# A change to a kernel

A Trainium2 kernel in Tile. Each change is traced through the code before it is run; then its result is given, and at the end why.

## The inputs

From the reference program:

~~~python
D_MODEL = 1024
BATCH = 1
SEQ = 2048
DEPTH = 1
N_HEADS_ATTN = 8
HEAD_DIM = 64
ATTN_WIDTH = N_HEADS_ATTN * HEAD_DIM
IDX_HEADS = 8
IDX_DIM = 32
TOPK_MAX = 256
Q_BLOCK = 128
CONV_WIDTH = D_MODEL - ATTN_WIDTH
CONV_GROUPS = 8
CONV_K = 3
MIX_WIDTH = ATTN_WIDTH + CONV_WIDTH
ROPE_THETA = 500000.0
ROPE_DIM = HEAD_DIM // 4
D_FF = ((-(-8 * D_MODEL // 3)) + 255) // 256 * 256
DEEPNORM_ALPHA = (2.0 * DEPTH) ** 0.25
DEEPNORM_BETA = (8.0 * DEPTH) ** -0.25
EPS = 1e-5
NEG_INF = -1e30
IN_SPLITS = (ATTN_WIDTH, HEAD_DIM, HEAD_DIM, IDX_HEADS * IDX_DIM, IDX_DIM, IDX_HEADS,
             CONV_WIDTH, CONV_WIDTH, CONV_WIDTH)
IN_COLS = sum(IN_SPLITS)
kernel_name = "hymba_dsa_shortconv_deepnorm_adaln"
_drawn_inputs = setup_inputs
def setup_inputs(seed: int = 0) -> dict:
    key = jax.random.key(seed)
    ks = jax.random.split(key, 17)
    n = jax.random.normal
    f32 = jnp.float32
    L = DEPTH
    return {
        "x": n(ks[0], (BATCH, SEQ, D_MODEL), f32),
        "c": n(ks[1], (BATCH, D_MODEL), f32),
        "w_ada": n(ks[2], (L, D_MODEL, 6 * D_MODEL), f32) * (D_MODEL ** -0.5),
        "b_ada": n(ks[3], (L, 6 * D_MODEL), f32) * 0.02,
        "w_in": n(ks[4], (L, D_MODEL, IN_COLS), f32) * (D_MODEL ** -0.5),
        "conv_w": n(ks[5], (L, CONV_K, CONV_WIDTH), f32) * (CONV_K ** -0.5),
        "attn_norm_g": 1.0 + 0.1 * n(ks[6], (L, ATTN_WIDTH), f32),
        "conv_norm_g": 1.0 + 0.1 * n(ks[7], (L, CONV_WIDTH), f32),
        "w_out": n(ks[8], (L, MIX_WIDTH, D_MODEL), f32) * (MIX_WIDTH ** -0.5) * DEEPNORM_BETA,
        "ln1_g": 1.0 + 0.1 * n(ks[9], (L, D_MODEL), f32),
        "ln1_b": 0.02 * n(ks[10], (L, D_MODEL), f32),
        "w_gate": n(ks[11], (L, D_MODEL, D_FF), f32) * (D_MODEL ** -0.5),
        "w_up": n(ks[12], (L, D_MODEL, D_FF), f32) * (D_MODEL ** -0.5),
        "w_down": n(ks[13], (L, D_FF, D_MODEL), f32) * (D_FF ** -0.5) * DEEPNORM_BETA,
        "ln2_g": 1.0 + 0.1 * n(ks[14], (L, D_MODEL), f32),
        "ln2_b": 0.02 * n(ks[15], (L, D_MODEL), f32),
    }
def setup_inputs(seed=0):
    import zlib
    import numpy as np
    out = dict(_drawn_inputs(seed))
    spreads = {}
    factors = {'conv_norm_g': 2.842, 'ln1_b': 2.831, 'ln2_b': 2.878, 'attn_norm_g': 2.959}
    for name, (base, spread) in spreads.items():
        noise = np.random.default_rng([zlib.crc32(name.encode()), seed]).standard_normal(out[name].shape)
        drawn = base * np.exp(spread * noise) if base else spread * noise
        out[name] = __import__('jax').numpy.asarray(drawn.astype(out[name].dtype))
    for name, factor in factors.items():
        out[name] = (out[name] * factor).astype(out[name].dtype)
    return out
~~~

## The kernel

This version passes the check below. Parts that the changes do not touch are left out, as marked.

~~~python
import math
from contextlib import ExitStack
from statistics import NormalDist
import numpy as np
import concourse.bass as bass
import concourse.tile as tile
from concourse import mybir
from concourse._compat import with_exitstack
F32 = mybir.dt.float32
F16 = mybir.dt.float16
BF16 = mybir.dt.bfloat16
I32 = mybir.dt.int32
# ... lines 13 to 15 left out
PSUM = bass.MemoryType.PSUM
DRAM = bass.MemoryType.DRAM
P = 128
D = 1024
S = 2048
NB = S // P
KT = D // P
NCH = 4
CH = 512
H = 8
DH = 64
# ... lines 27 to 30 left out
NF = DFF // P
NP = NF // 2
HM = (1, 2, 6, 5, 7, 3, 4)
# ... lines 34 to 37 left out
WS = 64.0
SS2 = 2.0 ** 80
WI_SCALE = float(np.float32(IH ** -0.5 * ID ** -0.5)) * SS2
# ... lines 41 to 46 stand in the diff
BG0 = 0
# ... lines 48 to 54 stand in the diff
def MDMA(nc): return nc.gpsimd.dma_start
LASTG = [(10, 1)]
VP = []
def GDMA(nc): return nc.sync.dma_start
MB = 4
PB = 5
# ... lines 61 to 81 left out
C_ID = 0
C_BLK = 128
C_MASK = 256
# ... lines 85 to 90 left out
C_IOTA = C_EXP + NB
C_DELTA = C_IOTA + 8
C_END = C_DELTA + 8
def constants():
# ... lines 95 to 97 left out
    t[:, C_BLK:C_BLK + P] = (p[:, None] // DH == p[None, :] // DH) / DH
    t[:, C_MASK:C_MASK + P] = np.where(p[None, :] > p[:, None], NEG, 0.0)
    inv = (500000.0 ** (-(np.arange(0, 16, 2) / 16))).astype(np.float32)
    ang = (np.arange(S, dtype=np.float32)[:, None] * inv[None, :]).astype(np.float64)
# ... lines 102 to 110 left out
            t[r, C_Z + b] = z
            t[r, C_SL + b] = 1.0 / (n * nd.pdf(z))
            t[r, C_N + b] = n
# ... lines 114 to 120 stand in the diff
def ties():
    return np.broadcast_to(-(np.arange(S) + 1).astype(np.float16), (P, S)).copy()
def rsqrt(V, pool, dst, src, eps):
    n = dst.shape[1]
# ... lines 125 to 128 left out
    V.tensor_scalar(v, src, eps, None, op0=ALU.add)
    V.tensor_scalar(i, v.bitcast(I32), 1, None, op0=ALU.logical_shift_right)
# ... lines 131 to 133 left out
        V.tensor_tensor(a, y, y, op=ALU.mult)
        V.tensor_tensor(a, a, v, op=ALU.mult)
        V.scalar_tensor_tensor(dst if k == 2 else y, a, 1.5, y, op0=ALU.add, op1=ALU.mult)
@with_exitstack
def body(ctx: ExitStack, tc: tile.TileContext, A, out, dbg=None, force=False):
    nc = tc.nc
    V, S_, G, T = nc.vector, nc.scalar, nc.gpsimd, nc.tensor
    dma = nc.sync.dma_start
    dbg = dbg or {}
    def dram(name, shape, dt):
        pool = ctx.enter_context(tc.tile_pool(name="d_" + name, bufs=1, space=DRAM))
        return pool.tile(shape, dt, name=name)
    qi_d = [dram(f"qi_d{b}", [P, IH * P], F16) for b in range(NB)]
    q_d = [dram(f"q_d{b}", [P, H * P], F16) for b in range(NB)]
# ... lines 148 to 150 left out
    xn_d = [dram(f"xn_d{b}", [P, D], F32) for b in range(NB)]
    h2_d = [dram(f"h2_d{b}", [P, KT * P], F32) for b in range(NB)]
    t_d = {m: dram(f"t_d{m}", [P, 2, 4, CH], F16) for m in HM[3:]}
    g_d2 = [{m: dram(f"gg_d{g}_{m}", [P, 4, NP, 2, P], F16) for m in HM} for g in range(2)]
    cp = ctx.enter_context(tc.tile_pool(name="cp", bufs=1))
    attn = ctx.enter_context(ExitStack())
    kp = attn.enter_context(tc.tile_pool(name="kp", bufs=1))
    ct = kp.tile([P, C_END], F32, name="ct")
    ident = ct[:, C_ID:C_ID + P]
    ident16 = cp.tile([P, P], F16, name="ident16")
    ones = cp.tile([P, P], F32, name="ones")
    G.memset(ones, 1.0)
    epst = cp.tile([P, 1], F32, name="epst")
    G.memset(epst, EPS)
    pp = cp.tile([P, 92], F32, name="pp")
    dma(pp, A["perpart"])
# ... lines 167 to 170 left out
    g_d = [dram(f"g_d{i}", [P, D], F32) for i in range(2)]
    k1T = kp.tile([P, S], F16, name="k1T")
    k2T = kp.tile([72, S], F16, name="k2T")
# ... lines 174 to 181 stand in the diff
    def tbank():
        return psf.tile([P, 1024], F16, tag="b", name="tb", bufs=4)
    p1 = ExitStack()
    wp = p1.enter_context(tc.tile_pool(name="wp", bufs=1))
    start = ExitStack()
    rp0 = start.enter_context(tc.tile_pool(name="rp0", bufs=1, side="right"))
    def raw(n, name):
        return rp0.tile([P, n], F32, tag="raw", name=name, bufs=RAW0)
    def split_w(dst_hi, dst_lo, w):
        S_.activation(dst_hi, w, AF.Copy, scale=WS)
        V.scalar_tensor_tensor(dst_lo, w, WS, dst_hi, op0=ALU.mult, op1=ALU.subtract)
    w1h = wp.tile([P, KT, G1N], F16, name="w1h")
    w1l = wp.tile([P, KT, G1N], F16, name="w1l")
    def load_w1(ks):
        for k in ks:
            r = raw(G1N, f"w1r{k}")
            dma(r, A["w1"][k * P:(k + 1) * P, 0:G1N])
# ... lines 199 to 202 left out
    V.tensor_scalar(th, th, 1.0, None, op0=ALU.add)
    V.reciprocal(th, th)
    V.tensor_tensor(ca, th, cc, op=ALU.mult)
    def ada_acc(j, hh):
        acc = rp0.tile([P, CH], F32, tag="ada", name=f"ada{j}{hh}", bufs=2)
        for kt in range(KT):
            w = raw(CH, f"wa{j}{hh}_{kt}")
            dma(w, A["w_ada"][kt * P:(kt + 1) * P, j * D + hh * CH:j * D + (hh + 1) * CH])
            if kt == 0:
                V.tensor_scalar(acc, w, ca[:, 0:1], 0.0, op0=ALU.mult, op1=ALU.add)
            else:
                V.scalar_tensor_tensor(acc, w, ca[:, kt:kt + 1], acc, op0=ALU.mult, op1=ALU.add)
# ... lines 215 to 219 left out
    def ada_rest():
        for j in (3, 4, 2, 5):
            for hh in range(2):
                cs = slice(j * D + hh * CH, j * D + (hh + 1) * CH)
                acc = vp.tile([P, CH], F32, tag="ada", name=f"ada{j}{hh}", bufs=1)
                for kt in range(KT):
                    w = vp.tile([P, CH], F32, tag="cr", name="wa", bufs=3)
                    dma(w, A["w_ada"][kt * P:(kt + 1) * P, cs])
                    if kt == 0:
                        G.tensor_scalar(acc, w, ca[:, 0:1], 0.0, op0=ALU.mult, op1=ALU.add)
                    else:
                        G.tensor_scalar(w, w, ca[:, kt:kt + 1], 0.0, op0=ALU.mult, op1=ALU.add)
                        G.tensor_tensor(acc, acc, w, op=ALU.add)
                    if kt % 2:
# ... lines 234 to 238 left out
                else:
                    bb = vp.tile([P, CH], F32, tag="cr", name=f"adab{j}{hh}", bufs=3)
                    dma(bb, A["b_ada"][0:1, cs].broadcast_to([P, CH]))
                    T.matmul(ps, ones, acc, start=True, stop=True)
                    V.tensor_tensor(bb, ps, bb, op=ALU.add)
                    dma(g_d[j == 5][:, hh * CH:(hh + 1) * CH], bb)
# ... lines 245 to 250 left out
    def new_h(c):
        return [hp.tile([P, KT, CH], F16, name=f"{x}{c}") for x in ("hi", "lo")]
    def make_h(c):
        hi, lo = new_h(c)
        for k in range(KT):
            r = wp.tile([P, CH], F32, tag="xr", name=f"xr{c}_{k}", bufs=XR)
            dma(r, A["xT"][k * P:(k + 1) * P, c * CH:(c + 1) * CH])
            modulate(r, k)
# ... lines 259 to 264 stand in the diff
        load_w1(ks)
        for j, dst in ((0, sh1[hh]), (1, sc1[hh])):
            pa = psf.tile([P, 1024], F32, tag="x", name="pa", bufs=2)
            ada_col(pa, ada_acc(j, hh), j, hh * 4, 4, dst, float(j))
        for k in ks:
            r = raw(CH, f"xr0_{k}")
            dma(r, A["xT"][k * P:(k + 1) * P, 0:CH])
            modulate(r, k)
            hi, lo = hts[0]
            S_.activation(hi[:, k], r, AF.Copy)
            (V if k % 2 else G).tensor_tensor(lo[:, k], r, hi[:, k], op=ALU.subtract)
# ... lines 276 to 281 stand in the diff
            for a, b in ((hi, wh), (hi, wl), (lo, wh)):
                T.matmul(ps, a[:, k, tsl], b[:, k, wsl], start=n == 0, stop=n == 3 * KT - 1)
                n += 1
    start.close()
    tks = ExitStack()
    tk = tks.enter_context(tc.tile_pool(name="tk", bufs=1, side="right", reuse_waits="tile"))
    tb_ = front.enter_context(tc.tile_pool(name="tb_", bufs=1, side="right", reuse_waits="tile"))
    tie = tb_.tile([P, S], F16, name="tie")
    dma(tie, A["ties"])
    kiT = tb_.tile([P, S], F16, name="kiT")
    wis = tb_.tile([P, NB, IH], F32, name="wis")
    def rope(E, pool, t16, nh, b):
        cosb = ct[:, C_ROPE_C + b * 16:C_ROPE_C + (b + 1) * 16].unsqueeze(1).broadcast_to([P, nh, 16])
        sinb = ct[:, C_ROPE_S + b * 16:C_ROPE_S + (b + 1) * 16].unsqueeze(1).broadcast_to([P, nh, 16])
# ... lines 296 to 299 left out
        E.tensor_tensor(t16[:, :, 0:8], ra[:, :, 0:8], rb[:, :, 8:16], op=ALU.subtract)
        E.tensor_tensor(t16[:, :, 8:16], ra[:, :, 8:16], rb[:, :, 0:8], op=ALU.add)
    def proj1(b):
        hi, lo = hts[b // 4]
        tsl = slice((b % 4) * P, (b % 4 + 1) * P)
        bsl = slice(b * P, (b + 1) * P)
        ps = bank()
        project(ps[:, 0:G1N], hi, lo, tsl, w1h, w1l, slice(0, G1N))
        t1 = wp.tile([P, G1N], F32, tag="t1", name=f"t1_{b}", bufs=2)
        S_.activation(t1, ps[:, 0:G1N], AF.Copy, scale=1.0 / WS)
        R = t1[:, 0:320].rearrange("p (h d) -> p h d", d=32)
        rope(getattr(nc, ROPE1), wp, R[:, :, 0:16], 10, b)
# ... lines 312 to 314 left out
        kb = R[:, 8:9].broadcast_to([P, 2, ID])
        V.tensor_copy(kd[:, :, 0], kb)
        V.tensor_tensor(kd[:, :, 1], kb, kd[:, :, 0], op=ALU.subtract)
        kk = t1[:, 288:352]
        k1 = ks[:, 128:256].rearrange("p (u d) -> p u d", u=2)
        V.tensor_copy(k1, kk.unsqueeze(1).broadcast_to([P, 2, DH]))
        V.tensor_tensor(ks[:, 256:320], kk, ks[:, 128:192], op=ALU.subtract)
        G.memset(ks[:, 320:328], 1.0)
# ... lines 323 to 325 left out
        for _ in range(SKEW):
# ... lines 327 to 351 left out
        ps = bank()
# ... lines 353 to 366 left out
        ps = psf.tile([P, 1024], F32, tag="x", name="xs", bufs=2)
# ... lines 368 to 391 left out
    def topk(blocks, scs):
# ... lines 393 to 411 left out
        tcur, lo, hi = sm("tc", 2), sm("lo", 2), sm("hi", 2)
# ... lines 413 to 417 left out
        V.tensor_tensor(a, sd, cst(C_Z), op=ALU.mult)
        V.tensor_tensor(t, a, mu, op=ALU.add)
# ... lines 420 to 494 left out
    early = len(GROUPS)
# ... lines 496 to 569 left out
        for _ in range(n):
# ... lines 571 to 579 left out
        live = []
# ... lines 581 to 593 left out
    wqp = p4.enter_context(tc.tile_pool(name="wqp", bufs=1, side="right", reuse_waits="tile"))
# ... lines 595 to 608 left out
    wca = p2.enter_context(tc.tile_pool(name="wca", bufs=1, reuse_waits="tile"))
# ... lines 610 to 618 left out
    qp = p3.enter_context(tc.tile_pool(name="qp", reuse_waits="tile", bufs=1))
    wcs = []
    for i in run_jobs([projq(b, *hts[b // 4]) for b in range(NB)], QPULL):
        if i == 4:
            wcs.append(load_wc(0, wca, lambda: qp.tile([P, CH], F32, tag="qr", name="qr", bufs=3)))
    p3.close()
    p4.close()
    vp = p2.enter_context(tc.tile_pool(name="vp", reuse_waits="tile", bufs=1))
# ... lines 627 to 630 left out
    def conv(c, t, hi, lo, wh, wl):
        pss = []
        for j in (1, 2, 0):
# ... lines 634 to 643 left out
            if j == 2:
                u = cv("u", F32, CH + 2)
                G.tensor_copy(u[:, 0:2], halo[:, t])
                V.scalar_tensor_tensor(u[:, 2:], ps, 1.0 / WS, g, op0=ALU.mult, op1=ALU.mult)
                G.tensor_copy(halo[:, t], u[:, CH:])
# ... lines 649 to 657 left out
        T.matmul(pv, ct[:, C_BLK:C_BLK + P], g, start=True, stop=True)
        S_.activation(g, pv, AF.Ln, bias=epst)
        S_.activation(g, g, AF.Exp, scale=-0.5)
        G.tensor_tensor(y, y, g, op=ALU.mult)
# ... lines 662 to 664 left out
        G.tensor_tensor(m[:, :, 1], y4, m[:, :, 0], op=ALU.subtract)
# ... lines 666 to 668 left out
    for t in range(4):
        for c in range(NCH):
            if c == 1 and t < 3:
                wcs.append(load_wc(t + 1, wca if t % 2 else vp, lambda: vp.tile([P, CH], F32, tag="cr", name="cr", bufs=3)))
            g = conv(c, t, *hts[c], *wcs[t])
            for j in range(3):
                next(g)
                if j == 0 and prev is not None:
                    for _ in prev:
                        pass
                pull(YPULL)
                next(ada, None)
            prev = g
    for _ in prev:
        pass
    for _ in ada:
        pass
# ... lines 686 to 707 stand in the diff
                    wol = ap.tile([P, KT, D], F16, name="wol")
                G.tensor_scalar(r, r, nrmg[:, k:k + 1], 0.0, op0=ALU.mult, op1=ALU.add)
                G.tensor_tensor(r, r, g1b, op=ALU.mult)
                split_w(woh[:, k], wol[:, k], r)
            V.tensor_tensor(sa, ln1g, sc2e, op=ALU.mult)
            V.tensor_tensor(sb, ln1b, sc2e, op=ALU.mult)
            V.tensor_tensor(sb, sb, sh2e, op=ALU.add)
# ... lines 715 to 725 stand in the diff
                if b:
                    G.memset(u[:, 0:P], 0.0)
                G.tensor_copy(u[:, b * P:n_all], u01)
            return qst, q2, u
        def maxima(b, qst, q2, u):
            n_all = (b + 1) * P
            nck = (n_all + 511) // 512
            mp = ap.tile([P, H, 4], F32, tag="mp", name=f"mp{b}", bufs=2)
            for h in range(H):
                for j in range(nck):
                    w = min(512, n_all - j * 512)
                    ps = mbank()
                    T.matmul(ps[:, 0:w], qst[:, h], k1T[:, j * 512:j * 512 + w], start=True, stop=True)
# ... lines 739 to 743 left out
            G.memset(mx[:, 0:64], 0.0)
            if nck > 1:
                V.tensor_reduce(mx[:, 64:72], mp[:, :, 0:nck], axis=AX.X, op=ALU.max)
            else:
# ... lines 748 to 756 stand in the diff
            parts = []
            for g in range(2):
                hs = slice(g * 4, g * 4 + 4)
                pl_ = psa.tile([P, CH], F32, tag="l", name="l", bufs=LB)
# ... lines 761 to 772 stand in the diff
            for h in range(H):
                g, hh = h // 4, h % 4
                ph, pr = parts[g]
                o = po[:, g, hh * 65:hh * 65 + 65]
                lhs = ph[:, hh * P:(hh + 1) * P]
                T.matmul(o, lhs, vst[:, kt, 64:129], start=kt == 0 and hh == 0, stop=False)
# ... lines 779 to 788 stand in the diff
            V.tensor_tensor(ms[:, 1], o3[:, :, 64], o3[:, :, 64], op=ALU.mult)
# ... lines 790 to 796 stand in the diff
            yield
# ... lines 798 to 805 stand in the diff
            yield
            z = ap.tile([P, D], F32, tag="z", name=f"z{b}", bufs=1)
            st = ap.tile([P, 2, 6], F32, tag="st", name=f"st{b}", bufs=2)
            for hh in range(2):
# ... lines 810 to 812 left out
                for k in (4, 5, 6, 7, 0, 1, 2, 3):
                    hi = ah[:, k] if k < 4 else mc[:, k - 4, 0]
                    lo = al[:, k] if k < 4 else mc[:, k - 4, 1]
                    for a, w in ((hi, woh), (hi, wol), (lo, woh)):
# ... lines 817 to 826 left out
            V.tensor_scalar(z, z, mv[:, 0:1], rs, op0=ALU.subtract, op1=ALU.mult)
            dma(xn_d[b], z)
# ... lines 829 to 831 left out
            for hh in range(2):
                ps = mbank()
                for k in range(4):
                    T.transpose(ps[:, k * P:(k + 1) * P], z[:, (hh * 4 + k) * P:(hh * 4 + k + 1) * P], ident)
                for k in range(4):
                    kk = hh * 4 + k
                    S_.activation(h2[:, kk], ps[:, k * P:(k + 1) * P], AF.Identity, scale=sa[:, kk:kk + 1],
                                  bias=sb[:, kk:kk + 1])
                yield
# ... lines 841 to 846 stand in the diff
                    next(job[0])
                    n -= 1
                    job[1] -= 1
                except StopIteration:
                    job[0] = None
        steps = [(p, b, kt) for p, b in enumerate(ORDER) for kt in range(b + 1)]
        held, peaks, tiles_, outs_, mixes = {}, {}, {}, {}, []
        def peak(p):
            if p < NB:
                b = ORDER[p]
                while background is not None and any(b in g for g in LATE) and b not in settled:
                    next(background)
# ... lines 859 to 912 stand in the diff
        for _ in range(FILL[0]):
            next(fill, None)
        advance(mixes[0], TAIL)
        for _ in range(FILL[1]):
            next(fill, None)
        advance(mixes[0], 999)
        for _ in fill:
            pass
# ... lines 921 to 939 stand in the diff
    temps = Ring("t", [P, CH], F32)
    prods = Ring("th", [P, CH], F32)
    outs = Ring("st", [P, 4, 2, P], F16)
    def left(E, a, y, m):
        if m == 6:
            E.tensor_tensor(a[0], a[0], a[2], op=ALU.subtract)
            E.tensor_tensor(y, a[3], a[0], op=ALU.subtract)
            return y
        if m == 5:
            E.tensor_tensor(a[2], a[2], a[3], op=ALU.add)
        if m == 3:
            E.tensor_tensor(a[1], a[1], y, op=ALU.subtract)
        return a[{1: 0, 7: 0, 2: 1, 3: 1, 5: 2, 4: 3}[m]]
    def right(E, b, y, m):
        if m == 7:
            E.tensor_tensor(y, b[3], b[1], op=ALU.subtract)
            return y
        if m == 5:
            E.tensor_tensor(b[1], b[1], b[0], op=ALU.subtract)
        if m == 6:
            E.tensor_tensor(b[0], y, b[0], op=ALU.add)
        if m == 4:
            E.tensor_tensor(b[2], b[2], b[0], op=ALU.subtract)
        return b[{1: 0, 6: 0, 5: 1, 2: 2, 4: 2, 3: 3}[m]]
    RIGHT = (1, 7, 5, 6, 2, 4, 3)
    MATS = ("wg", "wu")
    def raw_w(mat, p, r, hh):
# ... lines 967 to 1000 stand in the diff
            yield
    HT = [{}, {}]
    def prep_h(grp):
        for i in range(4):
            b = []
            for k in range(2):
                for t in range(2):
                    x = raws(f"hr{grp}{i}{t}{k}")
                    dma(x, h2_d[grp * 8 + t * 4 + i][:, k * CH:(k + 1) * CH])
# ... lines 1010 to 1016 stand in the diff
                    hi, lo = o[:, 0], o[:, 1]
# ... lines 1018 to 1024 stand in the diff
    def held_h(pool, grp, ms):
        for m in ms:
            HT[grp][m] = pool.tile([P, 2, 4, 4, P], F16, name=f"h{grp}_{m}")
    fe = [None]
    early_h = [None]
    W0 = {}
    def after_late():
# ... lines 1032 to 1038 stand in the diff
            for _ in late[0]:
                pass
            tks.close()
            fe[0] = ff.enter_context(tc.tile_pool(name="fe", bufs=1, side="right", reuse_waits="tile"))
            for r, n in ((wring, 8), (raws, 6), (sums, 2), (temps, 2), (prods, 1), (outs, 2)):
                r.add(fe[0], n)
            early_h[0] = ff.enter_context(ExitStack())
            pool = early_h[0].enter_context(tc.tile_pool(name="feh", bufs=1, side="right", reuse_waits="tile"))
            held_h(pool, 0, HM[:3])
# ... lines 1048 to 1053 left out
    def gated(dst, y, x):
        if x == 0:
            S_.activation(dst, y, AF.Tanh, scale=0.5 / WS)
# ... lines 1057 to 1075 stand in the diff
        x4 = x.rearrange("p (a t) -> p a t", t=P)
# ... lines 1077 to 1097 stand in the diff
                    V.tensor_tensor(u[x], ps, u[x], op=ALU.add)
                else:
                    y = v[x] if m == 3 else u[x]
                    V.tensor_tensor(y, ps, y, op=ALU.add)
                gated(gm, y, x)
                yield
            if m == 7:
                g[3] = gm
                put_g(p, grp, 4, gm)
            if m == 3:
                g[2] = gm
                y2 = sums(f"yg{grp}{p}")
                for q in (6, 7, 5):
                    put_g(p, grp, q, left(V if (p, grp) in LASTG else G, g, y2, q))
            if m == 4:
                g[1] = gm
                for q in (2, 3):
# ... lines 1115 to 1129 stand in the diff
        V.tensor_reduce(fl, fx, axis=AX.X, op=ALU.add)
        pf = bank_()
        T.matmul(pf[0:1, 0:1], fl, ones[:, 0:1], start=True, stop=True)
        V.tensor_scalar(fi, pf[0:1, 0:1], 1.0 if force else 0.0, 1.0, op0=ALU.add, op1=ALU.min)
        yield from head(bank_)
    tc_ = tks.enter_context(tc.tile_pool(name="tc_", bufs=1, side="right", reuse_waits="tile"))
    late[0] = late_topk(tc_)
    ahead = after_late()
    attention(ahead, at_block, unsettled)
# ... lines 1139 to 1145 stand in the diff
            for _ in head(lambda: ps2.tile([P, CH], F32, tag="f", name="f", bufs=4)):
                pass
    attn.close()
    psb = ctx.enter_context(tc.tile_pool(name="psb", reuse_waits="tile", bufs=1, space=PSUM))
# ... lines 1150 to 1165 stand in the diff
    def wd_slots(R):
        for n in range(24):
            yield R.tile([P, 2, CH], F16, name=f"wdr{n}")
        for n in range(8):
            yield wring(f"wdw{n}")
        for n in range(2):
            yield outs(f"wdt{n}").rearrange("p a x t -> p (a x t)").rearrange("p (x n) -> p x n", x=2)
        n = 0
        while True:
            yield fo[0].tile([P, 2, CH], F16, name=f"wdo{n}")
            n += 1
    def prep_wd():
        R = ff.enter_context(tc.tile_pool(name="fw", bufs=1, side="right", reuse_waits="tile"))
        gpool[0] = R
        slots = wd_slots(R)
        for p in range(NP):
            b = []
            for r in range(2):
                for hh in range(2):
                    x = raws(f"wd{p}_{r}{hh}")
                    dma(x, A["wd"][2 * p + r][:, hh * CH:(hh + 1) * CH])
                    b.append(x)
            y = sums(f"yd{p}")
            for m in RIGHT:
                x = right(V if p in VP else G, b, y, m)
                w = next(slots)
# ... lines 1192 to 1195 left out
    fo = [None]
    gpool = [None]
    pwd = prep_wd()
# ... lines 1199 to 1218 stand in the diff
                    pass
            if p == NP - 1 and grp == 0:
# ... lines 1221 to 1232 stand in the diff
                                 ("l2b", A["ln2_b"], None), ("g2b", g_d[1], None)):
            rows[name] = []
            for hh in range(2):
                t_ = prods("l1g0") if (name, hh) == ("l1g", 0) else fo[0].tile([P, CH], F32, name=f"{name}{hh}")
                dma(t_, src[0:1, hh * CH:(hh + 1) * CH].broadcast_to([P, CH]))
                if scale is not None:
                    V.tensor_scalar(t_, t_, scale, None, op0=ALU.mult)
                rows[name].append(t_)
    def second_norm(b, z, st):
# ... lines 1242 to 1247 left out
        for hh in range(2):
# ... lines 1249 to 1251 left out
            (V if b == NB - 1 else G).tensor_tensor(z[hh], z[hh], rows["l2b"][hh], op=ALU.add)
            dma(out[b * P:(b + 1) * P, ns], z[hh])
    PIECES = ((0, 4), (4, 8), (8, 11))
    def down(q, m, ps, p0, p1_):
        g = gpool[0].tile([P, 4, 2, P], F16, tag="gi", name=f"gi{q}_{m}{p0}", bufs=4)[:, 0:p1_ - p0]
        dma(g, g_d2[q // 4][m][:, q % 4, p0:p1_])
        for p in range(p0, p1_):
            while (HM[-1], p) not in wd_tiles or (HM[-2], p) not in wd_tiles:
                next(pwd)
            for n, (x, y) in enumerate(((0, 0), (0, 1), (1, 0))):
                T.matmul(ps, g[:, p - p0, x], wd_tiles[m, p][:, y], start=p == 0 and n == 0,
                         stop=p == NP - 1 and n == 2)
    for q in range(8):
        blocks = (q // 4 * 8 + q % 4, q // 4 * 8 + q % 4 + 4)
        banks = {}
        if q == 0:
            banks = {m: fbank() for m in HM}
            for piece in PIECES:
                for m in HM:
                    down(q, m, banks[m], *piece)
            load_rows()
        z = [raws(f"z{q}{k}") for k in range(4)]
        u = temps(f"du{q}")
        sts = [fo[0].tile([P, 2, 6], F32, tag="st6", name=f"fst{b}", bufs=3) for b in blocks]
        for m in HM:
# ... lines 1277 to 1289 left out
            if k is not None:
                b, hh = blocks[k // 2], k % 2
                E = V if (q, m) == (7, 4) else G
# ... lines 1293 to 1301 left out
def general_topk(tc, A, s_d, u_d):
    nc = tc.nc
    V, G, dma = nc.vector, nc.gpsimd, nc.sync.dma_start
    with tc.tile_pool(name="gp", bufs=2) as gp:
# ... lines 1306 to 1371 left out
~~~

## The check

Each version is built for the chip and then run in the instruction-level simulator with its race detector on. The run must end, and the outputs must be finite and agree with the reference within bounds. A version can fail by a data race, a semaphore race, a deadlock, NaN or inf, wrong values, a read of memory that it has not written, or a refusal by the build. The simulator fills memory that was never written with NaN and refuses most reads of bytes that still belong to an earlier tile. Tile gives a tile its slot at its first write; tiles of one tag take their slots in the order in which the code first writes them, while other ready work may be reordered; a deadlock over slots is found when the kernel is built. The race detector takes semaphore waits and drains, with what follows from them, as order. Queue order serves between TensorE's matmuls and transposes, except in the row-tile case below; on another engine it does not order a compute instruction's write after an earlier compute instruction's read, whatever the distance. It also counts as data races, when nothing orders them, two engines on one PSUM bank and 32-partition quadrant, reads included; two matmuls from different row tiles of one tiling mode into one bank and quadrant; and two Pool instructions in which different Q7 cores both read or both write the same 16 partitions, the cores being counted from each operand's start partition. A wait on an engine's compute instruction covers its earlier compute instructions. Most reads of SBUF or PSUM bytes last written under another tensor's name are refused, padding included.

## Change 1, to the kernel above

~~~diff
--- before.py
+++ after.py
@@ -41,6 +41,15 @@
 TGT = 252.0
 NITER = 9
 SKEW = 1
+H1V = (7, 5, 6, 4)
+H1G = (3, 2)
+I4S = False
+DVB = ()
+DVK = 0
+PW = PV = PF = PM = None
+BGP = None
+MXP = 400
+QN = 8
 GROUPS = [(2, 3, 4, 5), (6, 7, 8), (9, 10)]
 LATE = [(11, 12, 13), (14, 15)]
 BG = 1
@@ -48,7 +57,7 @@
 TAIL = 10
 HEAD = 2
 FILL = [2, 1]
-ORDER = [2, 4, 7, 0, 10, 1, 9, 3, 8, 5, 6, 11, 12, 13, 14, 15]
+ORDER = [2, 4, 7, 0, 10, 1, 9, 3, 8, 5, 6, 11, 13, 12, 15, 14]
 KEEP = 3
 LAG = 2
 LB = 2
@@ -114,7 +123,7 @@
     t[:, C_EXP:C_EXP + NB] = (np.arange(NB) + 1) * P - TOPK
     t[:, C_IOTA:C_IOTA + 8] = np.arange(1, 9)
     for r in range(8):
-        t[64 + r, C_DELTA + r] = 1.0
+        t[64 + r, C_DELTA + r] = -1.0
     return t
 def bits():
     return np.broadcast_to((1 << np.arange(30, -1, -1)).astype(np.int32), (P, 31)).copy()
@@ -174,8 +183,8 @@
     vst = kp.tile([P, NB, 129], F16, name="vst")
     flag = kp.tile([P, NB], F32, name="flag")
     front = ExitStack()
-    hp = front.enter_context(tc.tile_pool(name="hp", bufs=1))
-    psf = front.enter_context(tc.tile_pool(name="psf", bufs=1, space=PSUM))
+    hp = front.enter_context(tc.tile_pool(reuse_waits="tile", name="hp", bufs=1))
+    psf = front.enter_context(tc.tile_pool(reuse_waits="tile", name="psf", bufs=1, space=PSUM))
     ca = cp.tile([P, KT], F32, name="ca")
     def bank():
         return psf.tile([P, CH], F32, tag="b", name="b", bufs=4)
@@ -259,6 +268,9 @@
             S_.activation(hi[:, k], r, AF.Copy)
             G.tensor_tensor(lo[:, k], r, hi[:, k], op=ALU.subtract)
         return hi, lo
+    i1 = kp.tile([P, P], BF16, name="i1")
+    i4 = i1.unsqueeze(1).broadcast_to([P, 4, P])
+    u01 = kp.tile([P, P], BF16, name="u01")
     hts = [new_h(0)]
     for hh in range(2):
         ks = range(hh * 4, hh * 4 + 4)
@@ -276,6 +288,8 @@
         if hh == 0:
             dma(ct, A["const"])
             V.tensor_copy(ident16, ident)
+            G.tensor_copy(i1, ident)
+            G.tensor_copy(u01, ct[:, C_MASK:C_MASK + P])
     def project(ps, hi, lo, tsl, wh, wl, wsl):
         n = 0
         for k in range(KT):
@@ -686,22 +700,41 @@
     pull(100000)
     p2.close()
     front.close()
-    def attention(background=None, at_block=None, at_end=None):
-        at = ExitStack()
+    class Ring:
+        def __init__(self, tag, shape, dt):
+            self.tag, self.shape, self.dt, self.slots, self.i = tag, shape, dt, [], 0
+        def add(self, pool, n):
+            self.i = len(self.slots)
+            self.slots += [(pool, n)] * n
+        def drop(self, pool):
+            self.slots = [x for x in self.slots if x[0] is not pool]
+            self.i = 0
+        def __call__(self, name):
+            pool, n = self.slots[self.i % len(self.slots)]
+            self.i += 1
+            return pool.tile(self.shape, self.dt, tag=self.tag, name=name, bufs=n)
+    def attention(background=None, at_block=None, at_end=None, slim=False):
+        keep, lag, pb_, look, two, three = (1, 0, 1, 0, 1, 1) if slim else (KEEP, LAG, PB, 2, 2, 3)
+        at, aw = ExitStack(), ExitStack()
         ap = at.enter_context(tc.tile_pool(name="ap", reuse_waits="tile", bufs=1))
+        aq = [None]
+        qsts, q2s, uas = Ring("qst", [P, H, P], F16), Ring("q2", [72, H, P], F16), Ring("ua", [P, S], BF16)
+        for r in (qsts, q2s, uas):
+            r.add(ap, 1)
+        def open_aq():
+            aq[0] = aw.enter_context(tc.tile_pool(name="aq", reuse_waits="tile", bufs=1))
+            if look:
+                for r in (qsts, q2s, uas):
+                    r.add(aq[0], look)
         psa = at.enter_context(tc.tile_pool(name="psa", reuse_waits="tile", bufs=1, space=PSUM))
         psm = at.enter_context(tc.tile_pool(name="psm", reuse_waits="tile", bufs=1, space=PSUM))
         def mbank():
             return psm.tile([P, CH], F32, tag="m", name="m", bufs=MB)
-        i4 = ap.tile([P, 4, P], BF16, name="i4")
-        V.tensor_copy(i4, ident.unsqueeze(1).broadcast_to([P, 4, P]))
-        u01 = ap.tile([P, P], BF16, name="u01")
-        V.tensor_copy(u01, ct[:, C_MASK:C_MASK + P])
         def out_weights():
             g1b = ap.tile([P, D], F32, tag="z", name="g1b", bufs=1)
             dma(g1b, g_d[0])
             for k in range(KT):
-                r = ap.tile([P, D], F32, tag="x", name="wr", bufs=KEEP)
+                r = ap.tile([P, D], F32, tag="x", name="wr", bufs=keep)
                 dma(r, A["w_out"][k * P:(k + 1) * P])
                 if k == 0:
                     woh = ap.tile([P, KT, D], F16, name="woh")
@@ -715,11 +748,11 @@
             return woh, wol
         def loads(b):
             n_all = (b + 1) * P
-            qst = ap.tile([P, H, P], F16, tag="qst", name=f"qst{b}", bufs=3)
+            qst = qsts(f"qst{b}")
             dma(qst.rearrange("p h t -> p (h t)"), q_d[b])
-            q2 = ap.tile([72, H, P], F16, tag="q2", name=f"q2_{b}", bufs=3)
+            q2 = q2s(f"q2_{b}")
             dma(q2[0:64].rearrange("p h t -> p (h t)"), q_d[b][0:64])
-            u = ap.tile([P, S], BF16, tag="ua", name=f"ua{b}", bufs=3)
+            u = uas(f"ua{b}")
             if b >= 2:
                 dma(u[:, 0:n_all], u_d[b - 2])
             else:
@@ -748,9 +781,9 @@
                 V.tensor_copy(mx[:, 64:72], mp[:, :, 0])
             pm = mbank()
             T.transpose(pm[0:72, 0:P], mx, ident)
-            for h in range(H):
-                V.tensor_scalar(q2[64:72, h], pm[64:72, 0:P], ct[64:72, C_DELTA + h:C_DELTA + h + 1], -1.0,
-                                op0=ALU.mult, op1=ALU.mult)
+            for h in range(0, H, QN):
+                V.tensor_tensor(q2[64:72, h:h + QN], pm[64:72, 0:P].unsqueeze(1).broadcast_to([8, QN, P]),
+                                ct[64:72, C_DELTA + h:C_DELTA + h + QN].unsqueeze(2).broadcast_to([8, QN, P]), op=ALU.mult)
             yield
         def weigh(b, kt, qst, q2, u):
             ksl = slice(kt * P, (kt + 1) * P)
@@ -761,12 +794,12 @@
                 T.matmul(pl_, k1T[:, ksl], qst[:, hs], start=True, stop=False)
                 T.matmul(pl_, u[:, ksl], i4, start=False, stop=False)
                 T.matmul(pl_, k2T[:, ksl], q2[:, hs], start=False, stop=True)
-                p32 = ap.tile([P, CH], F32, tag="p32", name="p32", bufs=PB)
-                ph = ap.tile([P, CH], F16, tag="ph", name="ph", bufs=2 * LAG + 2)
-                pr = ap.tile([P, CH], F16, tag="pr", name="pr", bufs=2 * LAG + 2)
+                p32 = aq[0].tile([P, CH], F32, tag="p32", name="p32", bufs=pb_)
+                ph = aq[0].tile([P, CH], F16, tag="ph", name="ph", bufs=2 * lag + 2)
+                pr = aq[0].tile([P, CH], F16, tag="pr", name="pr", bufs=2 * lag + 2)
                 S_.activation(p32, pl_, AF.Exp, scale=DH ** -0.5)
                 S_.activation(ph, p32, AF.Copy)
-                G.tensor_tensor(pr, p32, ph, op=ALU.subtract)
+                (V if g and b in DVB and kt >= DVK else G).tensor_tensor(pr, p32, ph, op=ALU.subtract)
                 parts.append((ph, pr))
             return parts
         def values(b, kt, po, *parts):
@@ -779,10 +812,10 @@
                 T.matmul(o[:, 0:64], lhs, vst[:, kt, 0:64], start=False, stop=False)
                 T.matmul(o, pr[:, hh * P:(hh + 1) * P], vst[:, kt, 64:129], start=False, stop=kt == b and hh == 3)
         def finish(b, po):
-            ov = ap.tile([P, 2, 4, 65], F32, tag="ov", name=f"ov{b}", bufs=2)
+            ov = aq[0].tile([P, 2, 4, 65], F32, tag="ov", name=f"ov{b}", bufs=two)
             S_.activation(ov, po[:, :, 0:260].rearrange("p g (h d) -> p g h d", d=65), AF.Copy)
             o3 = ov.rearrange("p g h d -> p (g h) d")
-            sq = ap.tile([P, H, DH], F32, tag="asq", name=f"asq{b}", bufs=1)
+            sq = aq[0].tile([P, H, DH], F32, tag="asq", name=f"asq{b}", bufs=1)
             V.tensor_tensor(sq, o3[:, :, 0:64], o3[:, :, 0:64], op=ALU.mult)
             ms = ap.tile([P, 2, H], F32, tag="ms", name=f"ms{b}", bufs=2)
             V.tensor_reduce(ms[:, 0], sq, axis=AX.X, op=ALU.add)
@@ -790,7 +823,7 @@
             V.scalar_tensor_tensor(ms[:, 0], ms[:, 1], EPS * DH, ms[:, 0], op0=ALU.mult, op1=ALU.add)
             V.tensor_scalar(ms[:, 1], ms[:, 0], 1.0 / DH, None, op0=ALU.mult)
             rsqrt(V, ap, ms[:, 0], ms[:, 1], 0.0)
-            on = ap.tile([P, H, DH], F32, tag="on", name=f"on{b}", bufs=3)
+            on = ap.tile([P, H, DH], F32, tag="on", name=f"on{b}", bufs=three)
             V.tensor_tensor(on, o3[:, :, 0:64], ms[:, 0].unsqueeze(2).broadcast_to([P, H, DH]), op=ALU.mult)
             return on
         def mix(b, on, x, mc):
@@ -798,8 +831,8 @@
             pt = mbank()
             for k in range(4):
                 T.transpose(pt[:, k * P:(k + 1) * P], on[:, 2 * k:2 * k + 2].rearrange("p h d -> p (h d)"), ident)
-            ah = ap.tile([P, 4, P], F16, tag="ah", name=f"ah{b}", bufs=2)
-            al = ap.tile([P, 4, P], F16, tag="al", name=f"al{b}", bufs=2)
+            ah = ap.tile([P, 4, P], F16, tag="ah", name=f"ah{b}", bufs=two)
+            al = ap.tile([P, 4, P], F16, tag="al", name=f"al{b}", bufs=two)
             p4 = pt.rearrange("p (k t) -> p k t", t=P)
             S_.activation(ah, p4, AF.Copy)
             V.tensor_tensor(al, p4, ah, op=ALU.subtract)
@@ -841,6 +874,14 @@
             dma(h2_d[b], h2.rearrange("p k t -> p (k t)"))
             yield
         MIXN = 15
+        def at_(x):
+            return ExitStack() if x is None else tc.high_priority(offset=x)
+        def urgent(job, n):
+            if MXP is None:
+                advance(job, n)
+            else:
+                with tc.high_priority(offset=MXP):
+                    advance(job, n)
         def advance(job, n):
             while n > 0 and job[0] is not None:
                 try:
@@ -859,54 +900,67 @@
                 held[p] = loads(b)
                 peaks[p] = [maxima(b, *held[p]), H * ((b + 4) // 4) + 1]
         peak(0)
-        advance(peaks[0], 999)
-        peak(1)
+        urgent(peaks[0], 999)
         sa = ap.tile([P, KT], F32, name="sa")
         sb = ap.tile([P, KT], F32, name="sb")
         woh, wol = out_weights()
-        for i in range(len(steps) + LAG):
+        open_aq()
+        if look:
+            peak(1)
+        for i in range(len(steps) + lag):
             if i < len(steps):
                 p, b, kt = steps[i]
                 left = b - kt
                 if kt == 0:
-                    while mixes and mixes[0][2] <= p - KEEP:
+                    while mixes and mixes[0][2] <= p - keep:
                         advance(mixes.pop(0), 999)
-                    peak(p + 2)
-                    advance(peaks.pop(p), 999)
+                    if look or p:
+                        peak(p + look)
+                    urgent(peaks.pop(p), 999)
                     if at_block is not None:
                         at_block(p)
-                    mc = ap.tile([P, 4, 2, P], F16, tag="mc", name=f"mc{b}", bufs=KEEP)
+                    mc = ap.tile([P, 4, 2, P], F16, tag="mc", name=f"mc{b}", bufs=keep)
                     dma(mc, m_d[b // 4][:, b % 4])
-                    x = ap.tile([P, D], F32, tag="x", name=f"x{b}", bufs=KEEP)
+                    x = ap.tile([P, D], F32, tag="x", name=f"x{b}", bufs=keep)
                     dma(x, A["x"][b * P:(b + 1) * P])
                     outs_[p] = x, mc
-                tiles_[i] = weigh(b, kt, *held[p])
-            if i >= LAG:
-                pp_, pb, pk = steps[i - LAG]
+                with at_(PW):
+                    tiles_[i] = weigh(b, kt, *held[p])
+            if i >= lag:
+                pp_, pb, pk = steps[i - lag]
                 if pk == 0:
                     po = psa.tile([P, 2, CH], F32, tag="o", name=f"o{pb}", bufs=1)
-                values(pb, pk, po, *tiles_.pop(i - LAG))
+                with at_(PV):
+                    values(pb, pk, po, *tiles_.pop(i - lag))
                 if pk == pb:
                     held.pop(pp_)
-                    mixes.append([mix(pb, finish(pb, po), *outs_.pop(pp_)), MIXN, pp_])
+                    with at_(PF):
+                        on_ = finish(pb, po)
+                    mixes.append([mix(pb, on_, *outs_.pop(pp_)), MIXN, pp_])
             if i < len(steps):
                 if background is not None and i >= BG0:
                     for _ in range(BG):
-                        next(background, None)
+                        if BGP is None:
+                            next(background, None)
+                        else:
+                            with tc.high_priority(offset=BGP):
+                                next(background, None)
                 near, far = peaks.get(p + 1), peaks.get(p + 2)
                 if near is not None:
                     n = -(-near[1] // max(left - EARLY, 1))
                     if far is not None:
                         n = max(n, -(-(near[1] + far[1]) // max(left + ORDER[p + 1] - EARLY, 1)))
                     k = min(n, near[1]) if near[0] is not None else 0
-                    advance(near, k)
+                    urgent(near, k)
                     if far is not None and n > k:
-                        advance(far, n - k)
+                        urgent(far, n - k)
                 for _ in range(MIXR[min(len(mixes), 3)]):
                     if mixes:
-                        advance(mixes[0], 1)
+                        with at_(PM):
+                            advance(mixes[0], 1)
                         if mixes[0][0] is None:
                             mixes.pop(0)
+        aw.close()
         fill = at_end(mbank) if at_end is not None else iter(())
         while len(mixes) > 1:
             advance(mixes.pop(0), 999)
@@ -921,19 +975,6 @@
         at.close()
     late = [None]
     ff = ctx.enter_context(ExitStack())
-    class Ring:
-        def __init__(self, tag, shape, dt):
-            self.tag, self.shape, self.dt, self.slots, self.i = tag, shape, dt, [], 0
-        def add(self, pool, n):
-            self.i = len(self.slots)
-            self.slots += [(pool, n)] * n
-        def drop(self, pool):
-            self.slots = [x for x in self.slots if x[0] is not pool]
-            self.i = 0
-        def __call__(self, name):
-            pool, n = self.slots[self.i % len(self.slots)]
-            self.i += 1
-            return pool.tile(self.shape, self.dt, tag=self.tag, name=name, bufs=n)
     wring = Ring("w", [P, 2, CH], F16)
     raws = Ring("fr", [P, CH], F32)
     sums = Ring("ws", [P, CH], F32)
@@ -967,34 +1008,24 @@
         t = raws(f"{mat}{p}_{r}{hh}")
         dma(t, A[mat][2 * p + r][:, hh * CH:(hh + 1) * CH])
         return t
-    def prep_w(p, W, ops, early=True):
-        R = {}
+    BLOCKS = ((0, 0), (0, 1), (1, 0), (1, 1))
+    def prep_w(p, W, ops=HM, first=BLOCKS, then={}):
+        R, Y = {}, {}
         def load(r, hh):
             for mat in MATS:
                 R[mat, r, hh] = raw_w(mat, p, r, hh)
-        if early is None:
-            load(0, 1)
-            load(0, 0)
-            load(1, 0)
-        elif early is True:
-            for r, hh in ((0, 0), (0, 1), (1, 0), (1, 1)):
-                load(r, hh)
-        else:
-            for m, r, hh in ((5, 0, 0), (7, 1, 0), (3, 1, 1), (4, 0, 1)):
-                early(m)
-                load(r, hh)
+        for rh in first:
+            load(*rh)
         yield
-        Y = {}
         for m in HM:
-            if m == 6 and early is None:
-                load(1, 1)
+            if m in then:
+                load(*then[m])
             for mat in MATS:
-                if m == 6:
+                if m == 6 and len(ops) > 1:
                     Y[mat] = sums(f"y{mat}{p}")
-                if m not in ops and m != 6:
+                elif m not in ops:
                     continue
-                a = [R.get((mat, r, hh)) for r in range(2) for hh in range(2)]
-                x = left(G, a, Y.get(mat), m)
+                x = left(G, [R.get((mat, *rh)) for rh in BLOCKS], Y.get(mat), m)
                 if m in ops:
                     W[mat, m] = w = wring(f"w{mat}{p}_{m}")
                     split_w(w[:, 0], w[:, 1], x)
@@ -1010,7 +1041,7 @@
                     b.append(x)
             y = sums(f"yh{grp}{i}")
             for m in RIGHT:
-                x = right(G, b, y, m)
+                x = right(V if grp and m in H1V else G, b, y, m)
                 kept = HT[grp].get(m)
                 if kept is None:
                     o = outs(f"ht{grp}{i}_{m}").rearrange("p a x t -> p (a x t)").rearrange("p (x n) -> p x n", x=2)
@@ -1018,7 +1049,7 @@
                 else:
                     hi, lo = (kept[:, z, i].rearrange("p k t -> p (k t)") for z in range(2))
                 S_.activation(hi, x, AF.Copy)
-                V.tensor_tensor(lo, x, hi, op=ALU.subtract)
+                (G if grp and m in H1G else V).tensor_tensor(lo, x, hi, op=ALU.subtract)
                 if kept is None:
                     dma(t_d[m][:, :, i], o)
                 yield
@@ -1032,7 +1063,7 @@
         yield from late[0]
         while fe[0] is None:
             yield
-        yield from prep_w(0, W0, (1, 2, 6, 5), early=None)
+        yield from prep_w(0, W0, (1, 2, 6, 5), ((0, 1), (0, 0), (1, 0)), {6: (1, 1)})
         yield from prep_h(0)
     def at_block(p):
         if p == NB - 3:
@@ -1057,19 +1088,22 @@
             V.scalar_tensor_tensor(dst, dst, 1.0, y, op0=ALU.add, op1=ALU.mult)
         else:
             V.scalar_tensor_tensor(dst, dst, 0.5 / WS / WS, y, op0=ALU.mult, op1=ALU.mult)
-    def hidden1(bank_, W, h, u, g11, space):
-        for m in HM[:3]:
+    def hidden1(bank_, W, h, u, v, g11, space):
+        for m in HM[:4]:
             for x, mat in enumerate(MATS):
                 ps = bank_()
                 multiply(ps, W[mat, m], h[m])
                 if m == 1:
                     S_.activation(u[x], ps, AF.Copy)
                 elif m == 2:
-                    c = space(x)
+                    c = space("c", x)
                     V.tensor_tensor(c, ps, u[x], op=ALU.add)
                     gated(g11, c, x)
+                elif m == 6:
+                    V.tensor_tensor(u[x], ps, u[x], op=ALU.add)
                 else:
-                    V.tensor_tensor(u[x], ps, u[x], op=ALU.add)
+                    v[x] = space("v", x)
+                    V.tensor_tensor(v[x], ps, u[x], op=ALU.add)
                 yield
     def put_g(p, grp, m, x):
         o = outs(f"go{grp}{p}_{m}")
@@ -1077,21 +1111,14 @@
         S_.activation(o[:, :, 0], x4, AF.Copy)
         (V if (p, grp) in LASTG else G).tensor_tensor(o[:, :, 1], x4, o[:, :, 0], op=ALU.subtract)
         GDMA(nc)(g_d2[grp][m][:, :, p], o)
-    def hidden2(bank_, W, h, u, g11, p, grp):
-        v = {}
+    def hidden2(bank_, W, h, u, v, g11, p, grp):
         g = [g11, None, None, None]
         put_g(p, grp, 1, g11)
-        for m in HM[3:]:
-            if m != 5:
-                gm = prods(f"g{grp}{p}_{m}")
+        for m in HM[4:]:
+            gm = prods(f"g{grp}{p}_{m}")
             for x, mat in enumerate(MATS):
                 ps = bank_()
                 multiply(ps, W[mat, m], h[m])
-                if m == 5:
-                    v[x] = temps(f"v{grp}{p}_{x}")
-                    V.tensor_tensor(v[x], ps, u[x], op=ALU.add)
-                    yield
-                    continue
                 if m == 7:
                     y = temps(f"c{grp}{p}_{x}")
                     V.tensor_tensor(y, ps, v[x], op=ALU.add)
@@ -1115,15 +1142,26 @@
                     put_g(p, grp, q, left(V if (p, grp) in LASTG else G, g, y2, q))
     heads = {}
     def head(bank_):
-        if "u" not in heads:
-            heads["u"] = [temps(f"u{x}") for x in range(2)]
-            heads["g"] = prods("g11")
-            heads["x"] = sums("x11")
-        yield from hidden1(bank_, W0, HT[0], heads["u"], heads["g"], lambda x: heads["x"])
+        yield from hidden1(bank_, W0, HT[0], heads["u"], heads["v"], heads["g"],
+                           lambda k, x: heads["x"] if k == "c" else heads["v"][x])
     fi = cp.tile([1, 1], I32, name="fi")
+    few_s = ff.enter_context(ExitStack())
     def unsettled(bank_):
         for _ in ahead:
             pass
+        heads["u"] = [temps(f"u{x}") for x in range(2)]
+        heads["g"] = prods("g11")
+        held_h(early_h[0].enter_context(tc.tile_pool(name="fel", bufs=1, side="right", reuse_waits="tile")), 0, HM[3:])
+        few = few_s.enter_context(tc.tile_pool(name="few", bufs=1, side="right", reuse_waits="tile"))
+        heads["v"] = [few.tile([P, CH], F32, name=f"v{x}") for x in range(2)]
+        wring.add(few, 4)
+        for m in HM[3:]:
+            dma(HT[0][m].rearrange("p x a k t -> p (x a k t)"), t_d[m].rearrange("p x a n -> p (x a n)"))
+        for _ in prep_w(0, W0, (7, 3), ((0, 0), (1, 0), (1, 1)), {3: (0, 1)}):
+            pass
+        heads["x"] = sums("x11")
+        return flags(bank_)
+    def flags(bank_):
         fl = cp.tile([P, 1], F32, name="fl")
         fx = cp.tile([P, NB - 2], F32, name="fx")
         V.tensor_tensor(fx, flag[:, 2:], ct[:, C_EXP + 2:C_EXP + NB], op=ALU.not_equal)
@@ -1139,7 +1177,7 @@
     rv = nc.values_load(fi[0:1, 0:1], min_val=0, max_val=1)
     with tc.If(rv > 0):
         general_topk(tc, A, s_d, u_d)
-        attention()
+        attention(slim=True)
         for _ in prep_h(0):
             pass
         with tc.tile_pool(name="ps2", bufs=1, space=PSUM) as ps2:
@@ -1150,16 +1188,11 @@
     def fbank():
         return psb.tile([P, CH], F32, tag="f", name="f", bufs=8)
     hid = ExitStack()
-    late_h = early_h[0].enter_context(tc.tile_pool(name="fel", bufs=1, side="right", reuse_waits="tile"))
-    held_h(late_h, 0, HM[3:])
     fp = hid.enter_context(tc.tile_pool(name="fp", reuse_waits="tile", bufs=1))
     held_h(fp, 1, HM)
-    extra = ((wring, 6), (raws, 2), (sums, 2), (temps, 6), (prods, 4), (outs, 4))
-    for r, n in extra:
+    for r, n in ((wring, 2), (raws, 2), (sums, 2), (temps, 6), (prods, 4), (outs, 4)):
         r.add(fp, n)
-    def load_t(m):
-        dma(HT[0][m].rearrange("p x a k t -> p (x a k t)"), t_d[m].rearrange("p x a n -> p (x a n)"))
-    for _ in prep_w(0, W0, (7, 3, 4), load_t):
+    for _ in prep_w(0, W0, (4,), ((1, 1),)):
         pass
     Ws = W0
     wd_tiles = {}
@@ -1199,20 +1232,20 @@
     second = prep_h(1)
     for p in range(NP):
         nxt = {}
-        pw = prep_w(p + 1, nxt, HM) if p + 1 < NP else iter(())
+        pw = prep_w(p + 1, nxt) if p + 1 < NP else iter(())
         for grp in range(2):
             if p == 0 and grp == 0:
-                u, g11 = heads["u"], heads["g"]
+                u, v, g11 = heads["u"], heads["v"], heads["g"]
             else:
-                u = [temps(f"u{grp}{p}_{x}") for x in range(2)]
+                u, v = [temps(f"u{grp}{p}_{x}") for x in range(2)], {}
                 g11 = prods(f"g11_{grp}{p}")
-                for i, _ in enumerate(hidden1(fbank, Ws, HT[grp], u, g11, lambda x: temps(f"c11{grp}{p}_{x}"))):
+                for i, _ in enumerate(hidden1(fbank, Ws, HT[grp], u, v, g11, lambda k, x: temps(f"{k}h{grp}{p}_{x}"))):
                     if grp == 1 and i % 2:
                         if i == 1:
                             next(pw, None)
                         next(pw, None)
-            for i, _ in enumerate(hidden2(fbank, Ws, HT[grp], u, g11, p, grp)):
-                if grp == 1 and i % 2:
+            for i, _ in enumerate(hidden2(fbank, Ws, HT[grp], u, v, g11, p, grp)):
+                if grp == 1 and i % 2 and p:
                     next(pw, None)
             if p == 0 and grp == 0:
                 for _ in second:
@@ -1221,12 +1254,17 @@
                 early_h[0].close()
                 for _ in range(24):
                     next(pwd)
+        if p == 0:
+            few_s.close()
+            fq = hid.enter_context(tc.tile_pool(name="fq", reuse_waits="tile", bufs=1))
+            wring.slots[8:12] = [(fq, 4)] * 4
         for _ in pw:
             pass
         Ws = nxt
     hid.close()
-    for r, _ in extra:
+    for r in (wring, raws, sums, temps, prods, outs):
         r.drop(fp)
+        r.drop(fq)
     fo[0] = ctx.enter_context(tc.tile_pool(name="fo", reuse_waits="tile", bufs=1))
     def load_rows():
         for name, src, scale in (("l1g", A["ln1_g"], ALPHA * WS), ("l1b", A["ln1_b"], ALPHA * WS), ("l2g", A["ln2_g"], None),
~~~

### Trace

1. Hunks in order.
- Constants: new tuning names; `ORDER` swaps 12/13 and 14/15; `C_DELTA` diagonal becomes -1.0.
- `hp`, `psf` gain `reuse_waits="tile"`.
- `i1`, `u01` (256 B each) move to `kp`, copied by Pool; `i4` becomes a stride-0 view.
- `Ring` moves up; attention gets `slim`, and a second pool `aq` holding p32, ph, pr, ov, asq and two of three slots of qst/q2/ua.
- `maxima`: eight tensor_scalars become one tensor_tensor.
- `weigh`, `finish`, `mix`: buffer counts by name; `urgent` priorities.
- `prep_w` takes `first`/`then`; `prep_h(1)` mixes V and G.
- m=5 moves from hidden2 to hidden1.
- `unsettled` opens `fel`, `few` and prepares W0 7 and 3.
- `fp` loses four "w" slots; `fq` supplies them after p=0.

2. Does the delta operation keep its value and legality? One trip, h=0, QN=8. Output `q2[64:72, 0:8]` is [8,8,128]; `pm[64:72, 0:P]` is broadcast on the head dim, the ct slice on the token dim. Row 64+r keeps only head r, times -1, which equals the old `mult` by 1 and then by -1. One input is in PSUM, the other in SBUF, which is within the Trainium skill's limit of one PSUM tensor input for VectorE. All start at partition 64. The operation is legal and equal.

3. Are `i1` and `u01` written before they are read? `G.tensor_copy(i1, ident)` and `G.tensor_copy(u01, ct[...])` follow `dma(ct, A["const"])` in the hh==0 trip, in SBUF only, so Pool may do them. Readers come in attention, inside the life of `kp` (`attn.close()` follows the If). The matmul's moving operand `i4` still has shape [P,4,P], over one [P,512] bank.

4. Ring slots in the main attention. `qsts` starts with one `ap` slot, used by peak(0). `open_aq` adds two and sets i=1, so peaks 1 and 2 land in `aq`, peak 3 in `ap` again. At p=1, `peak(3)` reuses the tile of p=0, whose weigh calls are all issued by then. The middle and last trips repeat period 3. No slot is demanded while code written later still needs it.

5. Does the new `ORDER` break the late groups? At p=10 peak(12) asks for b=13 and pulls background until (11,12,13) is settled; p=12 asks for b=15 and pulls (14,15). `at_block` at p=13 then exhausts late and closes `tks`. `p == NB - 3` still finds no later group open.

6. Slim run: keep=1, lag=0, look=0. Peak(0) runs before the loop; at p=0 `if look or p` skips; at p=1 peak(1) loads after `held.pop(pp_)` of p=0, since lag 0 runs values in the same iteration. `mixes[0][2] <= p - keep` drains the mix of p=0 before the new mc and x. ph and pr have 2*0+2=2 buffers for two live parts; p32 one, consumed by ph and pr within each g. After `aw.close()` remaining mixes use `on`, `ah`, `al`, z, all in `ap`. No cycle appears.

7. W0 bookkeeping. The first prep, ops (1,2,6,5), loads (0,1),(0,0),(1,0): six raws; (1,1) comes at m=6, after m=2 freed the two (0,1) tiles. It fills "w" slots 0-7 in `fe`. In `unsettled`, `wring.add(few, 4)` sets i=8; ops (7,3) fill 8-11. There `first` is (0,0),(1,0),(1,1), so a[1] is None; m=6 uses a[0], a[2], a[3] only; m=7 returns a[0]; `{3: (0, 1)}` brings a[1] before `a[1] - y`, with raws already free. Skipping m=5 leaves a[2] unchanged, which neither 7 nor 3 reads afterwards. Then `fp` adds 2, i=12, and op 4 alone needs just a[3]; `elif m not in ops` skips m=6. All fourteen tiles are written.

8. Could p=0's next weights overwrite W0 early, or enter closed `few`? prep_w(1) starts at slot 0. In group 1's hidden1, pulls at i=1 (two), 3, 5, 7 give loads, then m=1, 2, 6, 5: slots 0-7, each after both of that m's multiplies. hidden2 pulls nothing for p=0 (`and p`). Then `few_s.close()`, slots 8:12 become `fq`, and 7, 3, 4 use 8-13. The list is 8 fe + 4 few + 2 fp, so the slice is the right one.

9. m=5 move: hidden1 forms u from 1, adds 6, then v = ps + u; hidden2 adds 7 to v, then 3 to v, 4 to u, as formerly. Temps per group: u 2, c 2, v 2, c 2 = 8, the ring's size. p=0 group 1's v takes slots 0 and 1, heads' u, already consumed by m=4 of group 0. `heads["v"]` lives in `few` until p=0 ends.

10. HT[0] 5, 7, 3, 4: is their source complete? `for _ in ahead` finishes prep_h(0), whose outs go to `t_d`; then the DMAs load `fel`. Tile tracks the DRAM tiles. In the If, prep_h(0) finds `kept` set for every m and writes the held tiles directly; head then recomputes. x11 holds one of two "ws" slots while each yh uses the other.

11. Stack order on the right: fe, feh, fel, few. `few_s.close()` runs after p=0; `early_h[0].close()` runs at `p == NP - 1`, so few leaves first. On the left, `aq` closes before `ap`.

12. Space at attention's end, in bytes. New right pools: fel 4×8192=32768, few 2×2048+4×2048=12288, together 45056. Freed aq: p32 10240, ph and pr 12288, qst 4096, q2 4096, ua 8192, ov 4160, asq 2048, together 45120. It fits by 64 bytes, and i4's move saves more. Slim drops 53280 bytes from ap and aq, more than the 45056 added.

13. Space at p=0. fp: held 57344, w 4096, raws 4096, sums 4096, temps 12288, prods 8192, outs 8192 = 98304. fe: 16384+12288+4096+4096+2048+4096 = 43008. feh 24576, fel 32768, few 12288. Sum 210944; the limit is about 212,800, leaving about 1,900 for cp. Printed cp tiles: ident16 256, ones 512, epst 32, pp 384, ca 32, fl 32, fx 64, fi 32 = 1344. Lines 167-170 and others are left out; the inputs packed in the 92 columns of pp suggest only small tiles remain. The margin is thin but not shown broken. general_topk's `gp` also gets 45056 less room than formerly; its tiles are left out.

14. `prep_h(1)` on mixed engines: V updates b[2] in place at m=4 after G has read it for `lo` at m=2, with no manual edge; Tile draws the semaphores from the accesses. All operands are SBUF from partition 0, so no quadrant or Pool-core mismatch arises.

15. Weighing. No certain fault was found. The riskiest new access is W0's tiles 7 and 3 in `few`, with prep_w(1) reusing that ring; `wring.slots[8:12] = [(fq, 4)] * 4`, after `few_s.close()` and with pulls held back by `and p`, closes it. The remaining doubt is a refusal for space at step 13. The forecast is a pass.

Verdict before the run: it passes the check (chance of passing: 77 in 100).

### Result

The version passed the check.

## Why change 1 passed

A near version deadlocked:

~~~text
DeadlockException: Deadlock detected!
Tile wwg2_1_30296 (needed by I-30297, InstActivation from kernel.py::198) is waiting for a slot of tag 'w' of pool 'fe' (bufs=8); all of that tag's slots are held by wwg1_1_29714, wwg1_2_29753, wwg1_5_29830, wwg1_6_29790, wwu1_1_29717, wwu1_2_29756, wwu1_5_29834, wwu1_6_29796.
Tile c10_0_29855 (needed by I-29856, InstTensorTensor from kernel.py::1122) is waiting for a slot of tag 't' of pool 'fp' (bufs=4); all of that tag's slots are held by u10_0_29667, u10_1_29668, vh10_0_29812, vh10_1_29827.
[cut]
~~~

From that version to this one:

~~~diff
--- before.py
+++ after.py
@@ -42,4 +42,6 @@
 NITER = 9
 SKEW = 1
+H1V = (7, 5, 6, 4)
+H1G = (3, 2)
 I4S = False
 DVB = ()
@@ -1040,5 +1042,5 @@
             y = sums(f"yh{grp}{i}")
             for m in RIGHT:
-                x = right(G, b, y, m)
+                x = right(V if grp and m in H1V else G, b, y, m)
                 kept = HT[grp].get(m)
                 if kept is None:
@@ -1048,5 +1050,5 @@
                     hi, lo = (kept[:, z, i].rearrange("p k t -> p (k t)") for z in range(2))
                 S_.activation(hi, x, AF.Copy)
-                V.tensor_tensor(lo, x, hi, op=ALU.subtract)
+                (G if grp and m in H1G else V).tensor_tensor(lo, x, hi, op=ALU.subtract)
                 if kept is None:
                     dma(t_d[m][:, :, i], o)
@@ -1189,5 +1191,5 @@
     fp = hid.enter_context(tc.tile_pool(name="fp", reuse_waits="tile", bufs=1))
     held_h(fp, 1, HM)
-    for r, n in ((wring, 2), (raws, 2), (sums, 2), (temps, 4), (prods, 4), (outs, 4)):
+    for r, n in ((wring, 2), (raws, 2), (sums, 2), (temps, 6), (prods, 4), (outs, 4)):
         r.add(fp, n)
     for _ in prep_w(0, W0, (4,), ((1, 1),)):
@@ -1257,5 +1259,4 @@
             fq = hid.enter_context(tc.tile_pool(name="fq", reuse_waits="tile", bufs=1))
             wring.slots[8:12] = [(fq, 4)] * 4
-            temps.add(fq, 2)
         for _ in pw:
             pass
~~~

The tightest place is the ring `temps`, whose tiles span matrix steps. In p=0, group 0 takes heads' u in slots 0 and 1 (`fe`) and c00 in 2 and 3. Group 1 then asks for u10, ch10, vh10 and c10, two each: eight tiles. `(temps, 6)` with two in `fe` gives eight slots, so u10 takes 4 and 5, ch10 6 and 7, vh10 0 and 1, and c10 2 and 3, where c00 is finished.

The near version had `(temps, 4)`, six slots. There u10 sits in 4 and 5, ch10 in 0 and 1, vh10 in 2 and 3, and c10 returns to `fp`. The message names that: c10_0 waits for tag 't' of pool 'fp', held by u10 and vh10. u10 is last used at m=4 (`y = v[x] if m == 3 else u[x]`), and vh10 is read for c10 and again at m=3, both written later. Likely g10_4 also waits behind g10_3 in tag "th", which closes the cycle. `temps.add(fq, 2)` came only after p=0. The 'w' line is likely a consequence: W1 is held for p=1 work that never ran.

The deciding rule, a tile waits for a free slot of its tag, is shown by the message; the counts come from the code.

On a chip. No chip run of this version is shown, and a pass in the simulator leaves that open.

The trace in hindsight. The forecast was right. Step 9 decided it: "u 2, c 2, v 2, c 2 = 8, the ring's size", which is the very count the near version broke. Step 15 ranked the W0 tiles above it.

Step 5 is false in "at p=10 peak(12) asks for b=13 and pulls background": the first request for a late block is at p=9, where `peak(p + look)` is peak(11), block 11, already in (11, 12, 13), and by then the one background pull per step has settled that group, so neither request pulls.

Step 9 is also false in "hidden2 adds 7 to v": at m=7 the code writes `ps` plus v into the new tile c and adds `ps` to u in place, and v itself changes only at m=3. The count of tiles is not affected.

The sums in steps 12 and 13 recount exactly: 45120 and 53280 bytes in step 12, and 210944 in step 13. Step 13's 45056 for `gp` leaves out the 512 bytes of `i1` and `u01`, which now stay in `kp`. Step 13 rested on left-out `cp` lines and a guess about small tiles; the pass settles that space doubt, and that of `gp`.

To carry over. When slots of a shared ring move to a pool opened later, count the tiles each group asks for while earlier ones are still to be read, against the slots present in the first group that needs them.
